# A change to a kernel

A Trainium2 kernel in raw Bass. Each change is traced through the code before it is run; then its result is given, and at the end why.

## The inputs

From the reference program:

~~~python
D_MODEL = 1024
BATCH = 1
SEQ = 512
DEPTH = 1
CHUNK = 64
N_LEFT_CHUNKS = 8
BAND = (N_LEFT_CHUNKS + 1) * CHUNK
A_HEADS = 8
A_HEAD_DIM = 64
A_WIDTH = A_HEADS * A_HEAD_DIM
REL_CLIP = 256
B_HEADS = 8
B_HEAD_DIM = 64
B_WIDTH = B_HEADS * B_HEAD_DIM
IDX_HEADS = 8
IDX_DIM = 32
TOPK_MAX = 256
Q_BLOCK = 128
ROPE_THETA = 500000.0
ROT_DIM_B = B_HEAD_DIM // 4
ROT_DIM_IDX = IDX_DIM // 4
EPS = 1e-6
NEG = -1e30
SPLIT_SIZES = (
    A_WIDTH, A_WIDTH, A_WIDTH, A_WIDTH,
    B_WIDTH, B_HEAD_DIM, B_HEAD_DIM, B_WIDTH,
    IDX_HEADS * IDX_DIM, IDX_DIM, IDX_HEADS,
    D_MODEL, D_MODEL,
)
IN_WIDTH = sum(SPLIT_SIZES)
DEPTH_2 = 2
N_MIXERS = 2
N_A_LAYERS = (DEPTH_2 + 1) // 2
N_B_LAYERS = DEPTH_2 // 2
HG_HEADS = 6
HG_KDIM = 128
HG_VDIM = 128
HG_CHUNK = 64
HG_F = HG_HEADS * HG_KDIM
HG_V = HG_HEADS * HG_VDIM
MLA_HEADS = 6
MLA_Q_LORA = 384
MLA_KV_LORA = 256
MLA_NOPE = 128
MLA_ROPE = 64
MLA_QK = MLA_NOPE + MLA_ROPE
MLA_VDIM = 128
ROPE_THETA_2 = 10000.0
MIX_W = 768
def setup_inputs(seed=0):
    out = dict(first_inputs(seed))
    for name, value in second_inputs(seed + 1).items():
        if name != "x":
            out[name + "_2"] = value
    return out
def setup_inputs(seed=0):
    import zlib
    import numpy as np
    out = dict(_drawn_inputs(seed))
    spreads = {}
    factors = {'norm_gain': 3.452,
     'b_merge': 8.0,
     'rel_bias': 5.569,
     'mix_norm_g_2': 3.402,
     'ffn_norm_g_2': 2.84,
     'mem_norm_g_2': 8.0,
     'mem_q_norm_g_2': 8.0,
     'mem_k_norm_g_2': 8.0,
     'conv_b_2': 2.913,
     'hg_lb_logits_2': 2.902,
     'hg_out_norm_g_2': 4.622,
     'mla_qa_norm_g_2': 8.0,
     'mla_kva_norm_g_2': 8.0,
     'mla_q_norm_g_2': 8.0,
     'mla_k_norm_g_2': 8.0}
    for name, (base, spread) in spreads.items():
        noise = np.random.default_rng([zlib.crc32(name.encode()), seed]).standard_normal(out[name].shape)
        drawn = base * np.exp(spread * noise) if base else spread * noise
        out[name] = __import__('jax').numpy.asarray(drawn.astype(out[name].dtype))
    for name, factor in factors.items():
        out[name] = (out[name] * factor).astype(out[name].dtype)
    return out
~~~

## The kernel

This version passes the check below. Parts that the changes do not touch are left out, as marked.

~~~python
import itertools
from contextlib import ExitStack
import numpy as np
import concourse.bass as bass
from concourse import mybir
F32 = mybir.dt.float32
F32R = mybir.dt.float32r
I32 = mybir.dt.int32
I8 = mybir.dt.int8
ALU = mybir.AluOpType
ACT = mybir.ActivationFunctionType
P = 128
TOK = 512
NT = TOK // P
D = 1024
# ... lines 16 to 22 left out
DH = 64
NHEAD = 8
IDXH = 8
IDXD = 32
# ... lines 27 to 30 left out
FF = 22
RING = 4
SPLIT = 2
SLAB = 1024
# ... lines 35 to 46 left out
        self.slabs, self.banks, self.kts, self.empties = slabs, banks, kts, empties
        self.done = slabs[-1] + 1
    def bank(self, t=0):
        return PLACE[self.banks[t]]
def plan_stream():
    jobs, emptied, place, before, n, u, at_ = {}, [], [], [], 0, 0, 0
    count = {"act": 0, "dve": 0}
    latest = {}
    def add(name, nslab, nbank, kts, who, among=(0, 1, 2, 3)):
        nonlocal n, u, at_
        jobs[name] = Job(list(range(n, n + nslab)), list(range(u, u + nbank)), kts, who)
        n += nslab
        for _ in range(nbank):
            count[who] += 1
            emptied.append((who, count[who]))
            b = among[at_ % len(among)]
            at_ = at_ % len(among) + 1
            place.append(b)
# ... lines 65 to 71 stand in the diff
    for k in range(4):
        add(f"ka{k}", 1, 1, KD, "dve")
    add("va", 4, NT, KD, "act")
    for g in ("qb", "ga", "gb"):
        for k in range(4):
# ... lines 77 to 127 left out
        add(f"uqn{k}", 1, 2, 3, "act")
    add("uv0", 1, NT, 2, "act")
    at_ = 0
    add("uv1", 1, NT, 2, "act", (4, 3, 0, 1))
    at_ = 0
    ffn(1)
# ... lines 134 to 139 stand in the diff
LATE = {2: 0, 4: KD, 5: 2 * KD, 6: 3 * KD}
def plan_heads():
    plan, idx, groups = {}, 0, {}
    for group, names, parts, m, nt in (("mk", [f"mk{l}{k}" for l in range(2) for k in range(2)], 1, 2, MEM // P),
                                       ("qm0", ["qm00", "qm01"], 1, 2, NT), ("hoa", ["ho0", "ho1", "ho2"], 1, 1, NT),
# ... lines 145 to 155 left out
HEADS, GROUPS = plan_heads()
# ... lines 157 to 173 left out
def build(nc, stream, xt_in, memt_in, pars, convp, consts, rope_tabs, toep, masks8, resets, cz_in, pos_in, out):
    with ExitStack() as ctx:
        BASE = 16512
        KB = 1024
        def at(name, shape, kb, dt=F32):
            return nc.alloc_sbuf_tensor_at(name, shape, dt, offset=BASE + int(kb * KB))
        def bank(name):
            return ctx.enter_context(nc.psum_tensor(name, [P, TOK], F32))
# ... lines 182 to 186 left out
        RAW = at("RAW", [P, RING, SLAB], 48)
        WH = at("WH", [P, SPLIT, SLAB], 64, F32R)
        WL = at("WL", [P, SPLIT, SLAB], 72, F32R)
        CONST = at("CONST", [P, 7, P], 80)
        IDENT, ONES, BONES, ROTB, ROTI, ROTM, CHB = (CONST[:, i, :] for i in range(7))
# ... lines 192 to 201 left out
        ST = at("ST", [P, 32], 114)
        NR = at("NR", [P, NT, 1], 114.25)
        HR = at("HR", [P, 2, 24, 1], 114.375)
# ... lines 205 to 209 left out
        VA = at("VA", [P, NT, 512], A0 + 16)
# ... lines 211 to 215 left out
        IK = at("IK", [P, TOK], A0 + 52)
        COSI = at("COSI", [P, TOK], A0 + 54)
        SINI = at("SINI", [P, TOK], A0 + 56)
        KBT = at("KBT", [P, TOK], A0 + 58)
# ... lines 220 to 258 left out
        QN = at("QN", [P, MLH, TOK], A0 + 0)
        KN = at("KN", [P, MLH, TOK], A0 + 16)
# ... lines 261 to 277 left out
        YLM = at("YLM", [P, 2, TOK], A0 + 68, F32R)
        HALF = [slice(0, DH), slice(DH, P)]
# ... lines 280 to 282 left out
        DBS = ctx.enter_context(nc.psum_tensor("DB", [P, 4, TOK], F32))
# ... lines 284 to 286 left out
        DB = [DBS[:, i, :] for i in range(4)] + [TB[:, :]]
# ... lines 288 to 308 left out
        raw_in = [sem(f"raw_in{i}") for i in range(RING)]
        hi_done = sem("hi_done")
        lo_done = sem("lo_done")
        hi_half = sem("hi_half")
        lo_half = sem("lo_half")
        slab_used = sem("slab_used")
        act_emptied = sem("act_emptied")
# ... lines 316 to 386 left out
        lv_w = sem("lv_w")
# ... lines 388 to 459 left out
        def steps_l():
            for j in range(0, MLH, 2):
                for i in range(NT):
                    for e in range(2):
# ... lines 464 to 466 left out
                        yield dict(rq=HR[:, GROUPS["qn"][0] % 2, c, :],
                                   both=HR[:, GROUPS["qn"][0] % 2, c - e:c - e + 2, 0], qk=[(QN[:, h, P * i:P * i + P], KN[:, h, 0:w]),
# ... lines 469 to 502 left out
        def _(sp):
            sp.dma_start(RAW[:, 0, :], stream[0]).then_inc(raw_in[0], 16)
            for k in range(0, KD, 2):
                sp.dma_start(X[:, k, :], xt_in[k]).then_inc(x_in[k], 16)
                if k == 4:
                    sp.dma_start(RAW[:, 1, :], stream[1]).then_inc(raw_in[1], 16)
            sp.dma_start(CONST[:, :, :], consts).then_inc(consts_in, 16)
            for j in range(2, RING):
                sp.dma_start(RAW[:, j, :], stream[j]).then_inc(raw_in[j], 16)
            for i, t in enumerate((COSI, SINI, COSB, SINB)):
                sp.dma_start(t[:, :], rope_tabs[i]).then_inc(tabs_in, 16)
            sp.dma_start(CZ[:, :], cz_in).then_inc(tabs_in, 16)
            sp.dma_start(CW[:, :, :, :], convp).then_inc(tabs_in, 16)
            with sp.Fori(1, NSLAB // RING) as it:
                for j in range(RING):
                    sp.wait_ge(lo_done, it * RING + (j - RING + 1))
                    sp.dma_start(RAW[:, j, :], stream[bass.ds(it * RING + j, 1)].rearrange("o p n -> (o p) n")
                                 ).then_inc(raw_in[j], 16)
            for m in range(KD):
                sp.wait_ge(dve_emptied, EMPTIED[JOBS[f"dn1{m}"].banks[0]][1])
                sp.dma_start(out[m], X[:, m, :]).then_inc(out_done, 16)
            sp.wait_ge(out_done, 16 * KD)
        @block.gpsimd
        def _(pool):
            def low(j, n):
                s = j % SPLIT
                pool.wait_ge(hi_done, n + 1)
                nc.gpsimd.tensor_tensor(WL[:, s, :], RAW[:, j, :], WH[:, s, :].bitcast(F32),
                                        ALU.subtract).then_inc(lo_done, 1)
            def lows(first, end):
                a, b = -(-first // RING), end // RING
                for n in range(first, a * RING):
                    low(n % RING, n)
                with pool.Fori(a, b) as it:
                    for j in range(RING):
# ... lines 538 to 546 stand in the diff
                b = HB[:, h, :]
                for l in range(8):
                    e = SB[:, l % 2, :]
                    if l >= 2:
                        pool.wait_ge(lv_x, 9 * h + l - 1)
                    elif h:
                        pool.wait_ge(lv_x, 9 * h - 2 * (l == 0))
                    if l < 7:
                        m = LEVELS[l]
                        bv = b.rearrange("p (n s m) -> p n s m", s=2, m=m)
                        ev = e.rearrange("p (n s m) -> p n s m", s=2, m=m)
                        ref = bv[:, :, 0, m - 1:m].broadcast_to([P, TOK // (2 * m), m])
                        nc.gpsimd.tensor_tensor(ev[:, :, 1, :], bv[:, :, 1, :], ref, ALU.subtract)
                        nc.gpsimd.tensor_tensor(ev[:, :, 0, :], ref, bv[:, :, 0, :], ALU.subtract).then_inc(lv_e, 1)
                    else:
# ... lines 562 to 575 stand in the diff
        def _(pe):
            mm = nc.tensor.matmul
            def wait_empty(u):
                if BEFORE[u] is not None:
                    who, c = EMPTIED[BEFORE[u]]
                    pe.wait_ge(act_emptied if who == "act" else dve_emptied, c)
            def feature_job(*args, **kw):
                for _ in feature_tiles(*args, **kw):
                    pass
            def feature_tiles(name, hi, lo, n=TOK, xready=None, inputs=None):
                job = JOBS[name]
                u = job.banks[0]
                wait_empty(u)
                o = DB[job.bank()][:, 0:n]
# ... lines 590 to 598 stand in the diff
                    if inputs is not None:
                        pe.wait_ge(*inputs(k))
                    mm(o, WH[:, s, c], hi(k), start=(k == 0), stop=False)
                    mm(o, WH[:, s, c], lo(k), start=False, stop=False)
                    last = mm(o, WL[:, s, c], hi(k), start=False, stop=(k == job.kts - 1))
                    if k % 8 == 7 or k == job.kts - 1:
                        last.then_inc(slab_used, 1)
# ... lines 606 to 609 left out
            def packed_tiles(name, operands):
                job = JOBS[name]
                sl = job.slabs[0]
                s = sl % SPLIT
                pe.wait_ge(lo_done, sl + 1)
                for a, (hi, lo) in enumerate(operands):
                    wait_empty(job.banks[a])
                    o = DB[job.bank(a)][:, :]
                    for k in range(job.kts):
                        i = a * job.kts + k
                        c = slice(P * i, P * i + P)
                        mm(o, WH[:, s, c], hi(k), start=(k == 0), stop=False)
                        mm(o, WH[:, s, c], lo(k), start=False, stop=False)
                        last = mm(o, WL[:, s, c], hi(k), start=False, stop=(k == job.kts - 1))
                    if a == len(operands) - 1:
                        last.then_inc(slab_used, 1)
                    yield
            def token_job(*args, **kw):
                for _ in token_tiles(*args, **kw):
                    pass
            def token_tiles(name, hi, lo, n, tiles=NT, xready=None):
# ... lines 631 to 640 stand in the diff
                            if k == 0:
                                wait_empty(job.banks[t])
                            o = DB[job.bank(t)][:, 0:n]
                            c, ts = slice(n * kk, n * kk + n), slice(P * t, P * t + P)
                            mm(o, hi(k)[:, ts], WH[:, s, c], start=(k == 0), stop=False)
                            mm(o, lo(k)[:, ts], WH[:, s, c], start=False, stop=False)
                            last = mm(o, hi(k)[:, ts], WL[:, s, c], start=False, stop=(k == job.kts - 1))
                        if kk == per - 1:
                            last.then_inc(slab_used, 1)
                        yield
            def xh(k):
                return XH[:, k, :]
            def xl(k):
# ... lines 654 to 722 left out
            def rotate(r, mat, src, ready):
                pe.wait_ge(*ready)
                if r >= 2:
                    pe.wait_ge(roped, r - 1 if r < 8 else r)
                mm(RB[r % 2 if r < 8 else 0][:, :], mat, src, start=True, stop=True).then_inc(rot_done, 1)
            def emptied(name, by=act_emptied):
                return by, EMPTIED[JOBS[name].banks[-1]][1]
# ... lines 730 to 744 left out
            def head_spread(name, bank_=None):
# ... lines 746 to 755 left out
                spread(bank_ if bank_ is not None else (SC[1], OB)[q % 2], src[:, 0:n]).then_inc(hs_rb, 1)
# ... lines 757 to 759 left out
            feature_job("vbiw", xh, xl, xready=0)
            feature_job("iq0", xh, xl)
            pe.wait_ge(consts_in, 16)
            norm_sum(0)
            pe.wait_ge(*emptied("vbiw"))
            for t in range(NT):
                last = nc.tensor.transpose(TB[:, 128 * t:128 * t + 72], SQ[0:72, 1, P * t:P * t + P], IDENT[0:72, 0:72])
# ... lines 767 to 780 stand in the diff
            pe.wait_ge(roped, 4)
            for i in range(1, NT):
                for four in range(IDXH // 4):
                    if n:
                        pe.wait_ge(irelu_done, n)
                    for h in range(4):
                        r = slice(IDXD * h, IDXD * h + IDXD)
                        mm(LOGIT[h][:, 0:P * (i + 1)], IQ[r, four, P * i:P * i + P], IK[r, 0:P * (i + 1)],
                           start=True, stop=True).then_inc(ilog_done, 1)
                        n += 1
                    feature_job(fill[n // 4 - 1], xh, xl)
# ... lines 792 to 799 left out
            pe.wait_ge(*emptied("ka3", dve_emptied))
            pe.wait_ge(*emptied("va"))
# ... lines 802 to 852 left out
            def level(h, l):
# ... lines 854 to 857 left out
                pe.wait_ge(lv_w, 10 * h + 1 if l == 7 else n + 1)
# ... lines 859 to 895 left out
            def output_spread(a):
                pe.wait_ge(*((ho_out, 4), (ho_out, 5), emptied("hg4", dve_emptied), (lv_cp, 59), (lv_cp, 60), (ho_out, 6))[a])
# ... lines 898 to 903 left out
            for h in range(HG):
                tiles = GATE_AT.get(h, [1, 2, 3, 4, 5, 7, 7, 8])
                for l in range(10):
                    if l:
                        level(h, l)
                    if h and l == 6:
                        if h == 1:
                            pe.wait_ge(*emptied("hg0", dve_emptied))
# ... lines 912 to 918 left out
                    if h == HG - 1 and l >= 7:
                        if l == 7:
                            pe.wait_ge(lv_w, 10 * h + 7)
# ... lines 922 to 937 left out
            pe.wait_ge(lv_w, 10 * HG - 1)
# ... lines 939 to 945 left out
            def tail(l, hi, lo, ni, inputs, jobs=range(KD)):
# ... lines 947 to 956 left out
                s0, u0 = ja.slabs[0], ja.banks[0]
                d0 = EMPTIED[u0 - 4][1]
                with pe.Fori(1, FF // 2) as it:
                    for j in range(4):
                        pe.wait_ge(dve_emptied, it * 4 + (d0 + j))
                        pe.wait_ge(lo_done, it * 4 + (s0 + j + 1))
# ... lines 963 to 969 left out
                        last.then_inc(slab_used, 1)
                jd = JOBS[f"dn{l}0"]
                s0, u0 = jd.slabs[0], jd.banks[0]
                d0 = EMPTIED[BEFORE[u0]][1]
                with pe.Fori(0, KD // 4) as it:
                    for j in range(4):
                        pe.wait_ge(dve_emptied, it * 4 + (d0 + j))
                        o = DB[j][:, :]
                        for k in range(FF):
                            sl = s0 + 3 * j + k // 8
                            s, c = sl % SPLIT, slice(P * (k % 8), P * (k % 8) + P)
                            if k % 8 == 0:
                                pe.wait_ge(lo_done, it * 12 + (sl + 1))
# ... lines 983 to 987 left out
                            if k % 8 == 7 or k == FF - 1:
                                last.then_inc(slab_used, 1)
# ... lines 990 to 1011 left out
            pe.wait_ge(*emptied("ckv1", dve_emptied))
# ... lines 1013 to 1021 left out
            pe.wait_ge(*emptied("cq2", dve_emptied))
# ... lines 1023 to 1061 left out
            attention(segments["lm"], [emptied("uv0")], itertools.chain(values, output),
                      lambda k: 1 if k == 0 else 2 * (k > n), [(qn_sum, 1), (hs_done, HEADS["kn5"][0] + 1)], [emptied("uv1")])
# ... lines 1064 to 1066 left out
        @block.scalar
        def _(act):
            A = nc.scalar.activation
            split_next = [0]
            def high(n, turn=0, turns=0):
# ... lines 1072 to 1078 stand in the diff
                    split_next[0] += 1
            def job_ready(name):
                split_past(name)
                act.wait_ge(slab_used, JOBS[name].done)
            def evac(name, dst, func=ACT.Copy, t=0, width=TOK, **kw):
                job_ready(name)
                A(dst, DB[JOBS[name].bank(t)][:, 0:width], func, **kw).then_inc(act_emptied, 1)
# ... lines 1086 to 1091 left out
            def norm_std(ni, n=TOK):
# ... lines 1093 to 1095 left out
                if ni == 3:
                    act.wait_ge(root_sq, 1)
                    A(ST[:, 12:16], ST[:, 4:8], ACT.Sqrt, scale=1.0 / D, bias=col("eps")).then_inc(std_done, 1)
                    return
                A(NR[:, 0:n // P, 0], SC[0][:, 0:n // P], ACT.Sqrt, scale=1.0 / D, bias=col("eps")).then_inc(std_done, 1)
            def late_tile(k, dk, b, gain, final=None):
# ... lines 1102 to 1104 left out
                if final is not None:
                    A(PB[:, b % 2, :], DB[b][:, :], ACT.Square, scale=final)
                    A(flat(X[:, dk, :]), DB[b][:, :], ACT.Identity, scale=final).then_inc(x_back, 1)
                    return
                A(flat(X[:, dk, :]), DB[b][:, :], ACT.Copy).then_inc(x_back, 1)
# ... lines 1110 to 1126 left out
            def attention(seg, after=None, ending=None, outputs=False):
                n = len(seg)
                def high_out(pair):
                    for s in pair:
                        if s["last"]:
                            act.wait_ge(pv_done, s["g"] // 2 + 1)
                            A(YH1[:, s["grp"] + 6 * (s["kind"] == "m1"), :], s["bank"][:, :], ACT.Copy).then_inc(o_high, 1)
                for k in range(n + 1):
# ... lines 1135 to 1146 left out
                    if k >= 1:
# ... lines 1148 to 1152 left out
                        A(pt, tb, ACT.Copy).then_inc(pt_done, 1)
# ... lines 1154 to 1159 left out
                act.dma_start(X[:, k, :], xt_in[k]).then_inc(x_in[k], 16)
            act.wait_ge(one_set, 1)
            A(ST[:, 30:31], ST[:, 31:32], ACT.Sqrt)
            high(0)
            act.wait_ge(pars_in, 16)
# ... lines 1165 to 1172 stand in the diff
            act.wait_ge(acc_done, ACC[0] + KD - 1)
            A(SQ[0:72, 1, :], DB[JOBS["vbiw"].bank()][0:72, :], ACT.Copy).then_inc(act_emptied, 1)
            norm_std(0)
            evac("iq0", IQ[:, 0, :])
            act.wait_ge(lb_e, 1)
            A(LBC[:, 0:18], LBC[:, 0:18], ACT.Exp).then_inc(lb_e, 1)
            act.wait_ge(vb_turned, 1)
            turned = TB[:, :].rearrange("p (t n) -> p t n", n=P)
            act.wait_ge(col_ready, 1)
            for t in range(NT):
                A(IW[:, t, :], turned[:, t, DH:DH + IDXH], ACT.Identity, scale=ST[:, 20 + t:21 + t])
# ... lines 1184 to 1191 stand in the diff
            for i in range(1, NT):
                w = P * (i + 1)
                for h in range(IDXH):
                    act.wait_ge(ilog_done, n + 1)
                    if n >= 4:
# ... lines 1197 to 1199 left out
                    if n in (4, 8):
                        split_past(f"qa{n // 4 + 1}")
                    elif n % 4 == 0:
                        split_past(f"ka{n // 4 - 3}")
# ... lines 1204 to 1211 stand in the diff
                split_past(name)
                act.wait_ge(xscaled, SCALED.index(name) + 1)
                evac(name, *args, **kw)
            for k in range(4):
# ... lines 1216 to 1218 left out
            def next_bias(s):
                done, at_ = divmod(s["g"] // 2 - 5, 4)
                if s is segments["ab"][s["g"] // 2][0] and at_ == 0 and done >= 0:
                    scaled_evac(f"za{done}", ZA[:, done, :], ACT.Identity, bias=col("bm0", done))
# ... lines 1223 to 1226 left out
            act.wait_ge(act_emptied, EMPTIED[JOBS["za7"].banks[0]][1])
# ... lines 1228 to 1243 left out
            for k in range(KD):
                for a in range(3 * k, min(3 * k + 3, 2 * KD)):
                    l, j = a // KD, a % KD
                    A(MXH[:, j, MEM * l:MEM * l + MEM], memory(j), ACT.Identity, scale=col(f"mem{l}", j)).then_inc(xh_done, 1)
# ... lines 1248 to 1254 left out
            def memory_values(l):
                job_ready(f"mv{l}")
                for t in range(2):
                    A(MVT[l][:, t, :], DB[JOBS[f"mv{l}"].bank(t)][:, 0:MEM], ACT.Identity, scale=ST[:, 28 + t:29 + t]
                      ).then_inc(act_emptied, 1)
# ... lines 1260 to 1276 left out
            act.wait_ge(act_emptied, EMPTIED[JOBS["qm01"].banks[0]][1])
            for k in range(2):
                head_square(HEADS[f"qm0{k}"][1][0], QM[:, k, :])
            for k in range(HG):
# ... lines 1281 to 1287 left out
                A(HK[:, k, :], b[:, :], ACT.Sigmoid, scale=-1.0).then_inc(act_emptied, 1)
            for k in range(HG):
                act.wait_ge(act_emptied, EMPTIED[JOBS[f"hf{k}"].banks[0]][1])
                A(HB[:, k, :], HB[:, k, :], ACT.Ln, scale=LBC[:, 30 + k:31 + k], bias=LBC[:, 24 + k:25 + k]).then_inc(hf_ln, 1)
            for k in range(HG):
                split_past(f"hq{k}")
                act.wait_ge(rscaled, HG + k + 1)
                A(HQ[:, k, :], DB[JOBS[f"hq{k}"].bank()], ACT.Silu).then_inc(act_emptied, 1)
            def split_to(name):
                while split_next[0] <= JOBS[name].slabs[-1]:
                    high(split_next[0])
                    split_next[0] += 1
            def values(k, tiles=range(NT)):
                for t in tiles:
                    A(HV[:, t, 384 * k:384 * k + 384], DB[JOBS[f"hv{k}"].bank(t)][:, 0:384], ACT.Identity,
                      scale=ST[:, 24 + t:25 + t]).then_inc(act_emptied, 1)
            def next_slab(s):
# ... lines 1305 to 1309 left out
                if s["g"] % 2 and k == 3:
                    act.wait_ge(slab_used, JOBS["hv0"].done)
                    values(0)
            attention(segments["m0"], next_slab, lambda: split_to("hg0"))
            def level(h, l):
                act.wait_ge(lv_e, 8 * h + l + 1)
                if l >= 2:
                    act.wait_ge(lv_w, 10 * h + l - 1)
                elif h:
                    act.wait_ge(lv_w, 10 * h - 3 + 2 * l)
                A(EX[l % 2][:, :], SB[:, l % 2, :], ACT.Exp).then_inc(lv_x, 1)
            act.wait_ge(slab_used, JOBS["hv1"].done)
            values(1, (0, 1))
            act.wait_ge(act_emptied, EMPTIED[JOBS["hv1"].banks[1]][1])
# ... lines 1324 to 1326 left out
            def head_out(h):
                act.wait_ge(ho_mm, h + 1)
                A(HQ[:, h, :], OB[:, :], ACT.Copy).then_inc(ho_out, 1)
# ... lines 1330 to 1336 left out
            def output_high(h, bank_):
                act.wait_ge(out_made, h + 1)
                A(YH[:, h, :], bank_, ACT.Copy).then_inc(yh_made, 1)
            def gate_tanh(h):
                act.wait_ge(rscaled, 2 * HG + h + 1)
                A(HGT[:, h, :], DB[JOBS[f"hg{h}"].bank()], ACT.Tanh, scale=0.5).then_inc(hg_tanh, 1)
            for h in range(HG):
# ... lines 1344 to 1353 left out
                if h >= 2:
                    act.wait_ge(lv_w, 10 * (h - 1))
                act.wait_ge(lv_e, 8 * h + 8)
                A(SQ[:, h % 2, :], HB[:, h, :], ACT.Exp).then_inc(lv_x, 1)
                act.wait_ge(lv_w, 10 * h + 6)
# ... lines 1359 to 1368 left out
            split_past(f"hg{HG - 1}")
            output_high(2, HOUT[2])
            head_out(HG - 1)
            head_sq(HG - 1)
            output_high(3, HOUT[3])
# ... lines 1374 to 1388 stand in the diff
                    late_tile(LATE[ni] + k, k, JOBS[f"wo{l}{k}"].bank(), col(f"ffn{l}", k))
                norm_std(ni)
                ja = JOBS[f"ua{l}_0"]
                s0, u0, base = ja.slabs[0], ja.banks[0], FF * l
                with act.Fori(0, FF // 2) as it:
                    for jj in range(2):
                        for e, dst in ((0, SB), (1, PB)):
                            j = 2 * jj + e
                            w = CW[:, l, bass.ds(it * 2 + jj, 1), :].rearrange("p o c -> p (o c)")
                            high(s0 + j + SPLIT, it, 4)
# ... lines 1399 to 1405 left out
                s0 = JOBS[f"dn{l}0"].slabs[0]
# ... lines 1407 to 1420 left out
            def evacuated(name, t=0):
                act.wait_ge(act_emptied, EMPTIED[JOBS[name].banks[t]][1])
# ... lines 1423 to 1453 left out
            def key_factors(*heads):
                for h in heads:
                    q = spread_of(f"kn{h}")
                    act.wait_ge(hs_rb, q - 1)
                    A(RH[q % 2].rearrange("p (t n) -> p t n", n=P) if q % 2 else RS[:, :].rearrange("p (t n) -> p t n", n=P),
                      HR[:, GROUPS["kn"][0] % 2, NT * h:NT * h + NT, :].broadcast_to([P, NT, P]), ACT.Copy).then_inc(hs_bc, 1)
            for k in range(3):
# ... lines 1461 to 1463 left out
                A(QR[:, k, :], b[:, :], ACT.Identity, scale=col("qn", 1)).then_inc(act_emptied, 1)
            kn = HR[:, GROUPS["kn"][0] % 2, 0:24, 0]
            act.wait_ge(kn_sum, 1)
            A(kn, kn, ACT.Sqrt, scale=1.0 / 192).then_inc(kn_std, 1)
# ... lines 1468 to 1481 left out
            def head_values(k):
                act.wait_ge(slab_used, JOBS[f"uv{k}"].done)
                for t in range(NT):
                    A(MV[:, t, 384 * k:384 * k + 384], DB[JOBS[f"uv{k}"].bank(t)][:, 0:384], ACT.Identity,
                      scale=VSCALE[:, t:t + 1]).then_inc(act_emptied, 1)
# ... lines 1487 to 1499 left out
        def _(dve):
# ... lines 1501 to 1518 left out
            def first_scaled(name):
                dve.wait_ge(slab_used, JOBS[name].done)
                b = DB[JOBS[name].bank()]
                V.tensor_tensor(b, b, ROOT0[:, :], ALU.mult).then_inc(xscaled, 1)
            def first_out(name, dst, scale=1.0):
                dve.wait_ge(slab_used, JOBS[name].done)
                V.scalar_tensor_tensor(dst, DB[JOBS[name].bank()], scale, ROOT0[:, :], ALU.mult, ALU.mult).then_inc(dve_emptied, 1)
# ... lines 1526 to 1565 left out
            def group_out(s):
# ... lines 1567 to 1576 left out
                else:
                    t = p + 6 * (s["kind"] == "m1")
                    dve.wait_ge(o_high, LATENT_OUT[t] - 10)
                    V.tensor_tensor(YL1[:, t, :], src, YH1[:, t, :].bitcast(F32), ALU.subtract).then_inc(o_out, 1)
# ... lines 1581 to 1583 left out
                low = YLM[:, p, :] if s["kind"] == "m0" else lo[:, t, :]
                V.tensor_tensor(low, src, hi[:, t, :].bitcast(F32), ALU.subtract).then_inc(o_out, 1)
                if src is not s["bank"]:
                    dve.wait_ge(o_out, s["group"] + 1)
            def attention(seg, beside=None, keep=False, between=None):
# ... lines 1589 to 1598 left out
                for k in range(n + 4):
# ... lines 1600 to 1603 left out
                    if k < n:
                        for s in seg[k]:
# ... lines 1606 to 1612 left out
                            last = V.tensor_tensor_reduce(out=SHIFT[g % 4][:, 0:s["w"]], in0=s["score"][:, 0:s["w"]], in1=s["bias"],
                                                          scale=-1.0, scalar=3.0e38, op0=ALU.add, op1=ALU.min, accum_out=least)
                            last.then_inc(score_read if "rq" in s else bm_done, 1)
                        if "rq" in s:
                            dve.wait_ge(score_read, s["g"] + 1 - SCALED0)
                            least = ST[:, s["g"] % 4 - 1:s["g"] % 4 + 1]
                            V.scalar_tensor_tensor(least, least, -1.0, s["both"], ALU.mult, ALU.mult).then_inc(bm_done, 2)
# ... lines 1620 to 1638 left out
            for k in range(KD):
                dve.wait_ge(x_in[k], 16)
                dve.wait_ge(xh_done, k + 1)
                V.scalar_tensor_tensor(XL[:, k, :], X[:, k, :], col("norm_gain", k), XH[:, k, :].bitcast(F32), ALU.mult,
                                       ALU.subtract).then_inc(xl_done, 1)
# ... lines 1644 to 1652 left out
            V.tensor_tensor(LBC[:, 12:18], lg[2], mx, ALU.subtract).then_inc(lb_e, 1)
# ... lines 1654 to 1656 left out
            V.tensor_scalar(ST[:, 20:24], NR[:, :, 0], float(IDXH ** -0.5 * IDXD ** -0.5), None, ALU.mult).then_inc(col_ready, 1)
# ... lines 1658 to 1789 left out
            def root_scaled(name):
                dve.wait_ge(slab_used, JOBS[name].done)
# ... lines 1792 to 1847 left out
            def output_low(h, bank_):
                dve.wait_ge(yh_made, h + 1)
                V.tensor_tensor(YL[:, YLSLOT[h], :], bank_, YH[:, h, :].bitcast(F32), ALU.subtract).then_inc(hs_done, 1)
            def weigh(h, l):
                n = 10 * h + l
                q_, k_, e = HQ[:, h, :], HK[:, h, :], EX[l % 2][:, :]
                if l < 7:
# ... lines 1855 to 1860 left out
                    V.tensor_tensor(v(PB[:, n % 3, :]), keys_and_queries(h, m), v(e), ALU.mult).then_inc(lv_w, 1)
                else:
# ... lines 1863 to 1866 left out
                    V.tensor_tensor(QX[:, :], q_, eb, ALU.mult).then_inc(lv_w, 1)
                    link(V.tensor_tensor(KX[:, :], k_, e, ALU.mult))
                    link(V.tensor_scalar(KX2[:, 1, :], KX[:, P:2 * P], eb[:, 3 * P - 1:3 * P], None, ALU.mult))
                    V.tensor_scalar(KX2[:, 0, :], KX[:, 0:P], eb[:, 2 * P - 1:2 * P], None, ALU.mult).then_inc(lv_w, 1)
                    dve.wait_ge(lv_w, 10 * h + 9)
                    V.tensor_scalar(KX2[:, 2, :], KX2[:, 0, :], eb[:, 3 * P - 1:3 * P], None, ALU.mult).then_inc(lv_w, 1)
            def place(h, l):
# ... lines 1874 to 1882 left out
                if l < 7:
                    m = LEVELS[l]
                    V.copy_predicated(PT[:, h % 2, :].rearrange("p (t n s m) -> p t n s m", t=NT, s=2, m=m)[:, :, :, 1, :],
                                      MSK[:, DH * l:DH * l + DH].rearrange("p (t n m) -> p t n m", t=1, m=m
                                                                           ).broadcast_to([P, NT, DH // m, m]),
                                      s[:, 0:DH * NT].rearrange("p (t n m) -> p t n m", t=NT, m=m)).then_inc(lv_cp, 1)
# ... lines 1889 to 1945 left out
            def tail(l, ni, gain):
                link(V.memset(SC[1][:, :], 0.0))
                for k in range(KD):
                    j = JOBS[f"wo{l}{k}"]
                    dve.wait_ge(slab_used, j.done)
# ... lines 1951 to 1958 left out
                s0, u0, base, c0 = ja.slabs[0], ja.banks[0], FF * l, chain[0]
                d0 = EMPTIED[u0][1]
                V.drain().then_inc(cv_g, 2)
                with dve.Fori(0, FF // 2) as it:
                    for jj in range(2):
                        pair = it * 2 + (base + jj)
                        for e, dst in ((0, SB), (1, PB)):
                            j = 2 * jj + e
                            dve.wait_ge(slab_used, it * 4 + (s0 + j + 1))
# ... lines 1968 to 1984 left out
                        V.tensor_tensor(gl, TMP[:, jj, :], gh.bitcast(F32), ALU.subtract).then_inc(g_done, 1)
                chain[0] = c0 + 6 * (FF // 2)
                jd = JOBS[f"dn{l}0"]
                s0, u0 = jd.slabs[0], jd.banks[0]
                if l == 0:
                    link(V.memset(SC[1][:, :], 0.0))
                with dve.Fori(0, KD // 4) as it:
                    for j in range(4):
                        dve.wait_ge(slab_used, it * 12 + (s0 + 3 * j + 3))
# ... lines 1994 to 2065 left out
            def keys(*heads):
                for h in heads:
                    r, half = head_root(f"kn{h}"), HALF[h % 2]
                    link(V.scalar_tensor_tensor(KN[:, h, :], KN[:, h, :], GAINQK, r, ALU.mult, ALU.mult))
                    V.tensor_tensor(KR[half, h // 2, :], KPR[half, :], r[half], ALU.mult).then_inc(hs_done, 1)
# ... lines 2071 to 2086 left out
def host_layout(inputs):
# ... lines 2088 to 2091 left out
    qa, ka, va, ga, qb, kb, vb, gb, iq, ik, iw, za, zb = (w_in[:, o[i]:o[i + 1]] for i in range(13))
    stream = np.zeros((NSLAB, P, SLAB), np.float32)
    def tiles(w):
        return w.reshape(-1, P, w.shape[1]).transpose(1, 0, 2)
    def feature(name, w):
        t = tiles(w)
        for a, n in enumerate(JOBS[name].slabs):
            part = t[:, 8 * a:8 * a + 8, :]
            stream[n, :, :part.shape[1] * P] = part.reshape(P, -1)
    def packed(name, ws):
        stream[JOBS[name].slabs[0], :, :P * JOBS[name].kts * len(ws)] = np.concatenate(
            [tiles(w) for w in ws], 1).reshape(P, -1)
    def token(name, w):
        t, slabs = tiles(w), JOBS[name].slabs
        per = t.shape[1] // len(slabs)
        for a, n in enumerate(slabs):
            part = t[:, per * a:per * a + per, :]
            stream[n, :, :per * w.shape[1]] = part.reshape(P, -1)
    def c(w, k):
        return w[:, P * k:P * k + P]
# ... lines 2112 to 2119 stand in the diff
    token("va", va)
    for k in range(KD):
        feature(f"za{k}", c(za, k))
        feature(f"zb{k}", c(zb, k))
        packed(f"pab{k}", [c(f["w_branch_a"][0], k), c(f["w_branch_b"][0], k)])
        feature(f"o1_{k}", c(f["w_out"][0], k))
        for l in range(2):
            w = c(f["w_out_2"][l], k).reshape(KD, P, P)
            feature(f"wo{l}{k}", w[WO1 if l else WO0].reshape(D, P))
            feature(f"dn{l}{k}", c(f["w_down_2"][l], k))
# ... lines 2130 to 2181 left out
        for half in range(2):
# ... lines 2183 to 2185 left out
    def rotation(head, rot):
        m, half = np.zeros((P, P), np.float32), rot // 2
# ... lines 2188 to 2197 left out
    def rope_table(head, rot):
        half = rot // 2
# ... lines 2200 to 2219 left out
    return dict(stream=stream, xt=xt, memt=memt, pars=pars, convp=convp, consts=consts, rope=rope_tabs,
                toep=toep, masks8=masks8, resets=resets, cz=cz, pos=f["positions_2"][0].astype(np.int32))
def kernel(**inputs):
# ... lines 2223 to 2226 left out
    for name, a in host_layout(inputs).items():
        a = np.ascontiguousarray(a)
        arrays[f"in_{name}_dram"] = a
        args.append(nc.dram_tensor(f"in_{name}_dram", a.shape, mybir.dt.from_np(a.dtype), kind="ExternalInput").ap())
# ... lines 2231 to 2235 left out
~~~

## The check

Each version is built for the chip and then run in the instruction-level simulator with its race detector on. The run must end, and the outputs must be finite and agree with the reference within bounds. A version can fail by a data race, a semaphore race, a deadlock, NaN or inf, wrong values, a read of memory that it has not written, or a refusal by the build. The simulator fills memory that was never written with NaN and refuses most reads of bytes that still belong to an earlier tile. The race detector takes semaphore waits and drains, with what follows from them, as order. Queue order serves between TensorE's matmuls and transposes, except in the row-tile case below; on another engine it does not order a compute instruction's write after an earlier compute instruction's read, whatever the distance. It also counts as data races, when nothing orders them, two engines on one PSUM bank and 32-partition quadrant, reads included; two matmuls from different row tiles of one tiling mode into one bank and quadrant; and two Pool instructions in which different Q7 cores both read or both write the same 16 partitions, the cores being counted from each operand's start partition. A wait on an engine's compute instruction covers its earlier compute instructions. Most reads of SBUF or PSUM bytes last written under another tensor's name are refused, padding included.

## Change 1, to the kernel above

~~~diff
--- before.py
+++ after.py
@@ -65,7 +65,7 @@
             before.append(latest.get(b))
             latest[b] = u
             u += 1
-    for k in ("vbiw", "iq0", "iq1", "ik", "kb"):
+    for k in ("vbiw", "iq0", "iq1", "ikb"):
         add(k, 1, 1, KD, "act")
     for k in range(4):
         add(f"qa{k}", 1, 1, KD, "dve")
@@ -134,6 +134,7 @@
     return jobs, emptied, place, before, n
 JOBS, EMPTIED, PLACE, BEFORE, NSLAB = plan_stream()
 NSLAB = -(-(NSLAB + SPLIT) // RING) * RING
+HALVED = list(range(JOBS["mk01"].slabs[0], JOBS["qm00"].slabs[0] + 1)) + [JOBS["wo02"].slabs[0]]
 SQB = {0: 0, 1: KD}
 ACC = {0: 0, 1: KD - 1, **{q: 2 * (KD - 1) + q - 2 for q in range(2, 7)}}
 XLB = {0: 0, 1: KD}
@@ -538,9 +539,20 @@
                         low(j, it * RING + j)
                 for n in range(b * RING, end):
                     low(n % RING, n)
+            def low_in_halves(n):
+                a, b = slice(0, SLAB // 2), slice(SLAB // 2, SLAB)
+                pool.wait_ge(hi_half, HALVED.index(n) + 1)
+                nc.gpsimd.tensor_tensor(WL[:, n % SPLIT, a], RAW[:, n % RING, a], WH[:, n % SPLIT, a].bitcast(F32),
+                                        ALU.subtract).then_inc(lo_half, 1)
+                pool.wait_ge(hi_done, n + 1)
+                nc.gpsimd.tensor_tensor(WL[:, n % SPLIT, b], RAW[:, n % RING, b], WH[:, n % SPLIT, b].bitcast(F32),
+                                        ALU.subtract).then_inc(lo_done, 1)
             s0 = JOBS["hg0"].slabs[0]
             lows(0, JOBS["za7"].done + SPLIT)
-            lows(JOBS["za7"].done + SPLIT, s0 + 1)
+            lows(JOBS["za7"].done + SPLIT, HALVED[0])
+            for n in HALVED[:-1]:
+                low_in_halves(n)
+            lows(HALVED[-2] + 1, s0 + 1)
             pool.wait_ge(decays_ready, 1)
             pool.wait_ge(exp_done, segments["m0"][-1][1]["g"] + 1)
             for h in range(HG):
@@ -562,14 +574,14 @@
                         bv = b.rearrange("p (n m) -> p n m", m=P)
                         nc.gpsimd.tensor_tensor(e.rearrange("p (n m) -> p n m", m=P),
                                                 bv[:, :, P - 1:P].broadcast_to([P, NT, P]), bv, ALU.subtract).then_inc(lv_e, 1)
-                    if l == 7:
+                    if h and l == 7:
                         low((s0 + h + 1) % RING, s0 + h + 1)
+                    if h == 1 and l == 1:
+                        pool.wait_ge(lv_w, 10)
+                        low((s0 + 1) % RING, s0 + 1)
             n = JOBS["wo02"].slabs[0]
             low((n - 1) % RING, n - 1)
-            for half, made, done in ((slice(0, SLAB // 2), hi_half, lo_half), (slice(SLAB // 2, SLAB), hi_done, lo_done)):
-                pool.wait_ge(made, 1 if made is hi_half else n + 1)
-                nc.gpsimd.tensor_tensor(WL[:, n % SPLIT, half], RAW[:, n % RING, half],
-                                        WH[:, n % SPLIT, half].bitcast(F32), ALU.subtract).then_inc(done, 1)
+            low_in_halves(n)
             lows(n + 1, JOBS["uv1"].done + SPLIT)
             lows(JOBS["uv1"].done + SPLIT, NSLAB)
         @block.tensor
@@ -590,9 +602,9 @@
                 for k in range(job.kts):
                     sl = job.slabs[k // 8]
                     s, c = sl % SPLIT, slice(P * (k % 8), P * (k % 8) + P)
-                    if name == "wo02" and k == 0:
-                        pe.wait_ge(lo_half, 1)
-                    elif k % 8 == 0 or name == "wo02" and k == 4:
+                    if sl in HALVED and k % 8 == 0:
+                        pe.wait_ge(lo_half, HALVED.index(sl) + 1)
+                    elif k % 8 == 0 or sl in HALVED and k % 8 == 4:
                         pe.wait_ge(lo_done, sl + 1)
                     if xready is not None:
                         pe.wait_ge(xl_done, xready + k + 1)
@@ -631,10 +643,13 @@
                 job = JOBS[name]
                 per = job.kts // len(job.slabs)
                 for j, sl in enumerate(job.slabs):
-                    pe.wait_ge(lo_done, sl + 1)
                     s = sl % SPLIT
                     for kk in range(per):
                         k = j * per + kk
+                        if sl in HALVED and kk == 0:
+                            pe.wait_ge(lo_half, HALVED.index(sl) + 1)
+                        elif kk == (per // 2 if sl in HALVED else 0):
+                            pe.wait_ge(lo_done, sl + 1)
                         if xready is not None:
                             pe.wait_ge(xl_done, xready + k + 1)
                         for t in range(tiles):
@@ -767,14 +782,13 @@
             last.then_inc(vb_turned, 1)
             feature_job("iq1", xh, xl)
             norm_spread(0)
-            feature_job("ik", xh, xl)
+            feature_job("ikb", xh, xl)
             pe.wait_ge(vb_turned, 2)
             rotate(0, ROTI, IQ[:, 0, :], emptied("iq0"))
             rotate(1, ROTI, IQ[:, 1, :], emptied("iq1"))
-            feature_job("kb", xh, xl)
             feature_job("qa0", xh, xl)
-            rotate(2, ROTI, IK[:, :], emptied("ik"))
-            rotate(3, ROTB, KBT[:, :], emptied("kb"))
+            rotate(2, ROTI, IK[:, :], emptied("ikb"))
+            rotate(3, ROTB, KBT[:, :], emptied("ikb"))
             feature_job("qa1", xh, xl)
             n = 0
             fill = ["qa2", "qa3", "ka0", "ka1", "ka2", "ka3"]
@@ -1072,7 +1086,11 @@
                 if n >= SPLIT:
                     act.wait_ge(slab_used, turn * turns + (n - SPLIT + 1))
                 act.wait_ge(raw_in[n % RING], turn * (16 * turns // RING) + 16 * (n // RING + 1))
-                A(WH[:, n % SPLIT, :], RAW[:, n % RING, :], ACT.Copy).then_inc(hi_done, 1)
+                if n in HALVED:
+                    A(WH[:, n % SPLIT, 0:SLAB // 2], RAW[:, n % RING, 0:SLAB // 2], ACT.Copy).then_inc(hi_half, 1)
+                    A(WH[:, n % SPLIT, SLAB // 2:], RAW[:, n % RING, SLAB // 2:], ACT.Copy).then_inc(hi_done, 1)
+                else:
+                    A(WH[:, n % SPLIT, :], RAW[:, n % RING, :], ACT.Copy).then_inc(hi_done, 1)
             def split_past(name):
                 while split_next[0] < JOBS[name].done + SPLIT:
                     high(split_next[0])
@@ -1165,8 +1183,7 @@
             for k in range(KD):
                 act.wait_ge(x_in[k], 16)
                 A(XH[:, k, :], X[:, k, :], ACT.Identity, scale=col("norm_gain", k)).then_inc(xh_done, 1)
-                if k == 4:
-                    high(1)
+            high(1)
             split_next[0] = SPLIT
             norm_squares(0, lambda k: X[:, k, :], lambda k: None)
             job_ready("vbiw")
@@ -1184,8 +1201,13 @@
                 last = A(VB[:, t, :], turned[:, t, 0:DH], ACT.Identity, scale=NR[:, t, :])
             last.then_inc(vb_turned, 1)
             evac("iq1", IQ[:, 1, :])
-            evac("ik", IK[:, :])
-            evac("kb", KBT[:, :])
+            job_ready("ikb")
+            both = DB[JOBS["ikb"].bank()]
+            for a in range(P // IDXD):
+                A(IK[IDXD * a:IDXD * a + IDXD, :], both[DH:DH + IDXD, :], ACT.Copy)
+            for half in HALF:
+                last = A(KBT[half, :], both[0:DH, :], ACT.Copy)
+            last.then_inc(act_emptied, 1)
             split_past("qa0")
             split_past("qa1")
             n = 0
@@ -1204,8 +1226,14 @@
             act.wait_ge(roped, 4)
             for p in range(2):
                 act.dma_start(TP[:, p, :, :], toep[p]).then_inc(toep_in[p], 16)
+            while split_next[0] < JOBS["va"].done + SPLIT - 1:
+                high(split_next[0])
+                split_next[0] += 1
+            act.wait_ge(slab_used, JOBS["va"].done)
             for t in range(NT):
-                evac("va", VA[:, t, :], ACT.Identity, t=t, scale=NR[:, t, :])
+                A(VA[:, t, :], DB[JOBS["va"].bank(t)][:, :], ACT.Identity, scale=NR[:, t, :]).then_inc(act_emptied, 1)
+                if t == 0:
+                    split_past("va")
             for k in range(4):
                 evac(f"qb{k}", QB[:, k, :], scale=DH ** -0.5)
             def scaled_evac(name, *args, **kw):
@@ -1374,15 +1402,7 @@
             group_std("hoc", 1.0 / P, 0)
             for a in range(4, HG):
                 output_high(a, HOUT[a])
-            def high_in_halves(name):
-                n = JOBS[name].slabs[0]
-                assert split_next[0] == n
-                act.wait_ge(slab_used, n - SPLIT + 1)
-                act.wait_ge(raw_in[n % RING], 16 * (n // RING + 1))
-                for half, made in ((slice(0, SLAB // 2), hi_half), (slice(SLAB // 2, SLAB), hi_done)):
-                    A(WH[:, n % SPLIT, half], RAW[:, n % RING, half], ACT.Copy).then_inc(made, 1)
-                split_next[0] = n + 1
-            high_in_halves("wo02")
+            split_to("wo02")
             def tail(l, ni):
                 for k in range(KD):
                     split_past(f"wo{l}{k}")
@@ -2112,8 +2132,7 @@
     feature("vbiw", np.concatenate([vb, iw, np.zeros((D, P - DH - IDXH), np.float32)], 1))
     feature("iq0", c(iq, 0))
     feature("iq1", c(iq, 1))
-    feature("ik", np.concatenate([ik] * 4, 1))
-    feature("kb", np.concatenate([kb] * 2, 1))
+    feature("ikb", np.concatenate([kb, ik, np.zeros((D, P - DH - IDXD), np.float32)], 1))
     for name, w in (("qa", qa), ("ka", ka), ("qb", qb), ("ga", ga), ("gb", gb)):
         for k in range(4):
             feature(f"{name}{k}", c(w, k))
~~~

### Trace

1. Hunks in order.
 - `plan_stream`: "ik" and "kb" become one job "ikb" (one slab and one bank fewer, one ACT count fewer).
 - `HALVED`: slabs from mk01 to qm00, plus wo02.
 - Pool: `low_in_halves` (WL, `hi_half`, `lo_half`, `lo_done`). The `lows` range is cut around HALVED. `low(s0 + 1)` moves from head 0, l=7 to head 1, l=1 behind `lv_w` 10.
 - PE: half waits in `feature_tiles` and `token_tiles`; ikb matmuls; rotates 2 and 3 wait on ikb.
 - ACT: `high` splits halved slabs; `high(1)` goes after the X loop; the ikb evacuation is six copies; va evacuation is reordered; `split_to("wo02")`.
 - Host: the ikb weight is `[kb, ik, zeros]`.

2. Shape of ikb. Columns are 64 + 32 + 32 = 128, so `t[:, 8a:8a+8]` fills 8*128 = 1024 columns, one slab. PSUM partitions 0-63 hold kb and 64-95 hold ik. ACT reads `both[DH:DH + IDXD, :]`, 32 partitions from 64, and writes IK at 0, 32, 64, 96. KBT gets `both[0:DH, :]` at 0 and 64. Do the six writes cover both tensors? 4*32 = 128 and 2*64 = 128, each under its own name, so no byte read by `rotate` is unwritten. The content equals the old concatenations of four ik and two kb.

3. Legality. Input and output of one ACT copy start in different quadrants. The Trainium skill's rule is that the partitions come from dim 0 of each operand, with a start address per operand; starts here are multiples of 32 with counts that fit, and both are F32 at aligned addresses.

4. Completion of ikb. Only the last copy carries `.then_inc(act_emptied, 1)`; a wait on it covers ACT's earlier copies. The plan counts one "act" bank for ikb, so the totals match. `rotate(2, ...)` and `rotate(3, ...)` both wait `emptied("ikb")`.

5. Start-up by numbers. Slabs and banks: vbiw 0/0, iq0 1/1, iq1 2/2, ikb 3/3, qa0 4/0, qa1 5/1. evac("iq0") splits up to slab 3: `high(3)` waits slab_used 2, which PE gives after iq0. evac("iq1") runs `high(4)` at slab_used 3. `job_ready("ikb")` runs `high(5)` at slab_used 4, which PE gives right after ikb. Could PE stand before ikb? It needs `norm_spread(0)`, and ACT issued `norm_std(0)` earlier. PE qa0 takes bank 0 after vbiw's count 1 and slab 4, both already made. `rotate(2)` then needs the ikb copies, which wait on nothing past slab_used 4. Next `split_past("qa0")` needs slab_used 5 and qa1's needs 6; PE reaches qa1 after `roped` 2, fed by rotates 0 and 1. No cycle shows.

6. `high(1)` after the X loop. vbiw needs slab 0 only; Pool takes hi_done in order 1, 2. The XH and XL loops do not wait on slab 1. iq0 merely starts later.

7. va. Four slabs, four banks; 12 banks precede it, so it has banks 0-3. ACT first splits up to va.done, whose wait is slab_used va.done - 1, reached inside va. Then it waits slab_used va.done, empties bank 0, and `split_past("va")` runs `high(va.done + 1)` at slab_used va.done, already met. qb0 reuses bank 0 after the t=0 copy. The increments on act_emptied are still four.

8. Halved slabs, writer side. `high(n)` waits slab_used n-1 before either half, so the WH and WL slot of slab n-2 is free. The first half raises hi_half, the second hi_done. Pool takes hi_half at index+1 and hi_done at n+1, in ACT's order. lo_done rises only with the second half, so SP's reload of RAW after lo_done covers both reads.

9. Reader side, `feature_tiles`. k=0..3 read columns 0-511 after lo_half; k=4 waits lo_done n+1. With eight tiles every slab waits lo_done before slab_used, so the next `high` does not overwrite WH under Pool. `token_tiles`: for mv, if 4 blocks of 256 share a slab, kk=0,1 are columns 0-511 and kk=2 waits lo_done. What if `per` is 1? Then the `elif` could never run. mv's exact slab count is left out; its width is MEM, which with two token tiles of 128 is 256, so one block per slab would waste three quarters of it, and no shown line indicates that. `packed_tiles` still waits lo_done in full.

10. PE may read one half while ACT or Pool writes the other. Those byte ranges are disjoint, [0,512) against [512,1024), so no overlap.

11. Cut ranges in `lows`. In a range inside one group of four the two Python `for` loops alone would repeat slabs: first 9, end 11 gives 9, 10, 11 and then 8, 9, 10. From qm00 to hg0 there are qm01, twelve hf and hq jobs and hv, so the second range is long. The range from za7.done + 2 to mk01 depends on the left-out order; the zb, pab and o1 jobs would appear to lie there. No fault can be drawn from the shown lines.

12. Moved `low(s0 + 1)`. Old place: after head 0's l=7. New: after the lv_e of head 1, l=1. lv_w reaches 10 from DVE's head-0 work: seven at l<7, then QX, KX2[0] and KX2[2]. Those need head 0's lv_e, already issued. Does Pool withhold something DVE needs for it? Head 1's l=0 and l=1 wait lv_x 7 and 9, all from head 0. ACT's split of s0+1 had to exist before head 1 in the passing order, so the later wait is weaker. The default gate tiles start at l=1; the GATE_AT entries are left out. PE's `level(1, 1)` waits lv_w 12, which needs lv_e for l=0 and 1, already given. Order low(s0+1), low(s0+2) at head 1 l=7 is kept.

13. Did the lost hi_done wait at head 0, l=7 guard SB? Head 1 l=0 writes SB[0] after lv_x 7, which counts l=0..6; l=1 writes SB[1] after lv_x 9. Both reuses are guarded by themselves.

14. wo02. `split_to("wo02")` calls the same halved `high`, with the same waits as the removed function. hi_half and lo_half now stand at len(HALVED), and PE asks `HALVED.index(sl) + 1`. In the Fori loops n starts beyond wo02, so none of them meets HALVED.

15. Bank shift. Later jobs move by one bank, up to the next `at_ = 0`. The tails write `DB[j]` with fixed j, so ua and dn must start on bank 0. `at_ = 0` is printed before ffn(1); for ffn(0) the line is left out. A count from the visible names is 3 mod 4 before the change, so a natural alignment was not what the passing version relied on. That points to a reset.

16. Weighing. No certain fault is found. The riskiest new access is PE's early read of a half slab, closed by `elif k % 8 == 0 or sl in HALVED and k % 8 == 4` with lo_done; the moved Pool low is next. The remaining doubt lies in left-out plan lines. Forecast: the check is expected to pass.

Verdict before the run: it passes the check (chance of passing: 80 in 100).

### Result

The version deadlocked.

~~~text
DeadlockException: Deadlock detected!
simulate(): machine quiescent with 6 timeline(s) still parked — deadlock:
  The program has branches, so an instruction said to be still to come may never run.
  Core 0: PL is stuck at I-567 (TensorTensor, kernel.py:531): hi_done (Sem104) is 267 and must be >= 268. Everything found on this core that adds to it has run; ACT I-9287 (Activation, kernel.py:1093) is the last in program order.
  Core 0: PE is stuck at I-12353 (EventSemaphore): barrier_Pool_Activation_PE_DVE_SP_release (Sem97) is 0 and must be >= 1. PL I-12360 (EventSemaphore) would add 4, but comes 6 instructions after I-567, where PL is stuck.
  Core 0: ACT is stuck at I-12351 (EventSemaphore): barrier_Pool_Activation_PE_DVE_SP_release (Sem97) is 0 and must be >= 1. PL I-12360 (EventSemaphore) would add 4, but comes 6 instructions after I-567, where PL is stuck.
  Core 0: SP is stuck at I-12357 (EventSemaphore, just after kernel.py:524): barrier_Pool_Activation_PE_DVE_SP_release (Sem97) is 0 and must be >= 1. PL I-12360 (EventSemaphore) would add 4, but comes 6 instructions after I-567, where PL is stuck.
  Core 0: DVE is stuck at I-12355 (EventSemaphore): barrier_Pool_Activation_PE_DVE_SP_release (Sem97) is 0 and must be >= 1. PL I-12360 (EventSemaphore) would add 4, but comes 6 instructions after I-567, where PL is stuck.
~~~

## Trying a fix

PL waits for `hi_done` 268 and has 267; ACT has run every split. The barrier lines of PE, ACT, SP and DVE only follow from this. Pool's last range ends at `NSLAB`, rounded up to a multiple of `RING`; ACT's splits likely end at the last job's done plus `SPLIT`. Merging "ik" and "kb" into "ikb" takes one slab away: before, 266 + 2 = 268 needed no rounding; now 265 + 2 = 267 rounds to 268. Pool therefore asks for slab 267, which ACT never splits. A 268th ACT split would need `slab_used` 266, but PE gives only 265, so Pool's end must match ACT's. SP still loads slab 267, now without a consumer; its completion needs a wait before the kernel ends.

~~~diff
--- before.py
+++ after.py
@@ -524,4 +524,5 @@
                 sp.dma_start(out[m], X[:, m, :]).then_inc(out_done, 16)
             sp.wait_ge(out_done, 16 * KD)
+            sp.wait_ge(raw_in[RING - 1], 16 * (NSLAB // RING))
         @block.gpsimd
         def _(pool):
@@ -584,5 +585,5 @@
             low_in_halves(n)
             lows(n + 1, JOBS["uv1"].done + SPLIT)
-            lows(JOBS["uv1"].done + SPLIT, NSLAB)
+            lows(JOBS["uv1"].done + SPLIT, JOBS[f"dn1{KD - 1}"].done + SPLIT)
         @block.tensor
         def _(pe):
~~~

Pool now ends with slab 266 and `hi_done` 267, which ACT supplies. SP's last reload waits for `lo_done` 264, below the new total of 267, and its last load brings `raw_in[3]` to 16 * 67, so the added wait ends. The cut range closes with three single slabs after its loop. The risk is that `dn17` is not the last job, or that the deadlock hid a race or wrong values in the half slabs; the first is unlikely, since ACT's count agrees. Chance of passing: 79 in 100.

The patched version passed the check.

The run confirms that ending Pool's range at `dn17`'s done plus `SPLIT` clears the deadlock and hides no other fault that the check finds; the patched version was not run on a chip. It cures the fault and gives up no part of the change. SP still loads one padding slab that nothing splits. That this load "needs a wait before the kernel ends" is not proven, since no run left the added `raw_in` wait out. That ACT ends at the last job's done plus `SPLIT` was a guess at left-out lines.

## Why change 1 failed

The deciding rule comes from the code: a wait must not exceed the increments that exist, and `low` for slab n waits for `hi_done` to reach n + 1. What protected Pool's last range before the change was a plan whose total plus `SPLIT` was already a multiple of `RING`, so the rounding added nothing. A chip would hang too, since the Trainium skill's page on debugging hangs names unsatisfiable semaphore waits as a cause.

The trace in hindsight. Step 1 recorded "one slab and one bank fewer". Step 5 numbered the slabs only through the start-up, and step 15 followed only the banks, so the slab count was never carried to the end of the stream. No step visited `NSLAB = -(-(NSLAB + SPLIT) // RING) * RING`, although it is printed as context in the diff. Step 11 looked at the range cuts around HALVED and never at the last call, `lows(JOBS["uv1"].done + SPLIT, NSLAB)`.

That Pool and ACT end on the same slab was assumed. The printed code asks for a comparison: `split_past` stops at `done + SPLIT`, while Pool stops at the rounded number. If the passing kernel ends cleanly under that rule, its total plus 2 is a multiple of 4, and one slab fewer leaves remainder 3 and one slab without a split. The patched version gives Pool the unrounded end.

Step 15's "3 mod 4 before the change" has no derivation, since plan lines are left out, and a count over the whole plan gives 1 mod 4. Step 16's "No certain fault is found" fell with the missed end count.

To carry over. When a change alters the number of streamed slabs, recount the last index that each engine loads, splits and consumes, above all where one bound is rounded up to a ring size and another is not.
